# A change to a kernel

A Trainium2 kernel in Tile. Each change is traced through the code before it is run; then its result is given, and at the end why.

## The inputs

From the reference program:

~~~python
D_MODEL = 1024
BATCH = 1
SEQ = 512
DEPTH = 2
CHUNK = 64
Q_BLOCK = 128
HEAD_DIM = 128
N_MIX_HEADS = D_MODEL // HEAD_DIM
MIX_WIDTH = N_MIX_HEADS * HEAD_DIM
A_HEADS = N_MIX_HEADS // 2
B_HEADS = N_MIX_HEADS - A_HEADS
C_HEADS = N_MIX_HEADS // 2
D_HEADS = N_MIX_HEADS - C_HEADS
A_HALF = HEAD_DIM // 2
A_W = A_HEADS * HEAD_DIM
B_W = B_HEADS * HEAD_DIM
C_W = C_HEADS * HEAD_DIM
D_W = D_HEADS * HEAD_DIM
CONV_W = 4
ROPE_THETA = 10000.0
RMS_EPS = 1e-6
PLE_DIM = 256
N_GROUPS = 4
EXPERTS_PER_GROUP = 4
N_EXPERTS = N_GROUPS * EXPERTS_PER_GROUP
TOP_K_IN_GROUP = 2
EXPERT_FF = D_MODEL // 2
EVEN_SPLITS = (A_W, A_W, A_W, B_W, B_W, B_W, B_W, B_HEADS, B_HEADS)
ODD_SPLITS = (C_W, C_W, C_W, C_W, C_HEADS, C_HEADS, D_W, D_W, D_W, D_HEADS)
EVEN_IN = sum(EVEN_SPLITS)
ODD_IN = sum(ODD_SPLITS)
kernel_name = 'hybrid_chunk_causal_trunk'
_first_inputs = setup_inputs
_narrow_inputs = setup_inputs
~~~

The reference program's inputs, by name, type and shape:

~~~text
x: float32 [1, 512, 1024]
p: float32 [2, 1, 512, 256]
norm_mix: float32 [2, 1024]
norm_ffn: float32 [2, 1024]
norm_final: float32 [1024]
ab_w_in: float32 [1, 1024, 3592]
ab_w_out: float32 [1, 1024, 1024]
a_lam_q1: float32 [1, 64]
a_lam_k1: float32 [1, 64]
a_lam_q2: float32 [1, 64]
a_lam_k2: float32 [1, 64]
a_subln: float32 [1, 128]
b_conv: float32 [1, 4, 1024]
b_igate_bias: float32 [1, 4]
b_fgate_bias: float32 [1, 4]
b_norm: float32 [1, 128]
cd_w_in: float32 [1, 1024, 3596]
cd_w_out: float32 [1, 1024, 1024]
c_conv: float32 [1, 4, 1536]
c_a_log: float32 [1, 4]
c_dt_bias: float32 [1, 4]
c_norm: float32 [1, 128]
d_fgate_bias: float32 [1, 4]
moe_w_group: float32 [2, 1024, 4]
moe_b_group: float32 [2, 4]
moe_w_router: float32 [2, 1024, 16]
moe_b_router: float32 [2, 16]
moe_w_gate: float32 [2, 16, 1024, 512]
moe_w_up: float32 [2, 16, 1024, 512]
moe_w_down: float32 [2, 16, 512, 1024]
ple_w_gate: float32 [2, 1024, 1024]
ple_w_proj: float32 [2, 256, 1024]
~~~

## The kernel

This version passes the check below. Parts that the changes do not touch are left out, as marked.

~~~python
import math
from contextlib import ExitStack
import concourse.bass as bass
import concourse.tile as tile
from concourse import mybir
from concourse._compat import with_exitstack
F32 = mybir.dt.float32
F32R = mybir.dt.float32r
BF = mybir.dt.bfloat16
I32 = mybir.dt.int32
AF = mybir.ActivationFunctionType
OP = mybir.AluOpType
AX = mybir.AxisListType
S = 512
DM = 1024
T = 4
KD = 8
NH = 4
HD = 128
NE = 16
FF = 512
EPS = 1e-6
NEG = -1e30
NX = 7
C_ID, C_IOTA, C_I16, C_E128, C_ONE, C_PIDX, C_GLOB = 0, 128, 256, 272, 288, 289, 296
C_MT, C_CH, C_LT, C_SEL, C_LOAD = 296, 424, 552, 680, 896
C_MN, C_COS, C_SIN, C_EVEN = 1192, 1704, 2216, 1536
C_BAND, C_MP, C_MS, C_ODD, C_END = 2728, 3624, 3752, 1152, 3880
P_SUB, P_BN, P_CN, P_CB, P_CC, P_GE, P_GO, P_RB, P_END = 0, 1, 2, 3, 35, 83, 86, 89, 91
RAW, SPLIT, MORE = 3, 4, 3
RB = {"v": 4, "w": 8, "c0": 10, "c1": 10}
PB = {"m": 4, "w": 4}
ODD_ORDER = ["C0", "C1", "V", "D0", "C2", "C3", ("C0", "C1"), "D1", ("D0", "C2"), "D2", "D3", ("C3", "D1", "D2", "D3")]
EVEN_OUT = [(0, 1, 2, 3), (4, 5, 6, 7)]
def _head(name):
    return int(name[1]) + (NH if name[0] == "D" else 0)
def _outs(heads):
    return [("out", nh, heads[i], heads[i + 1]) for nh in range(2) for i in range(0, len(heads), 2)]
def _layer_units(layer):
    if layer == 0:
        u = [("T", 2, k) for k in range(4)] + [("gates", 0)]
        for n in range(NH):
# ... lines 43 to 46 left out
        for heads in EVEN_OUT:
            u += _outs(heads)
    else:
        u = [("gates", 1)]
        for o in ODD_ORDER:
            if o == "V":
                u += [("T", 8, k) for k in range(4)]
            elif isinstance(o, tuple):
                u += _outs([_head(n) for n in o])
            else:
                u += [("F", i, int(o[1])) for i in ((0, 1, 2, 3) if o[0] == "C" else (6, 7))]
    if len(u) % 2:
        u += [("pad",)]
    u += [("router", layer), ("p", layer), ("pp", 0), ("pp", 1)]
    for e in range(NE + 1):
        u += [(m, e, k) if e < NE else ("pad",) for m in ("gate", "up") for k in range(4)]
        u += [("down", e - 1, k) if e else ("pad",) for k in range(4)]
    for nh in range(2):
        u += [("pg", nh, k) for k in range(4)]
    return u
UNITS = _layer_units(0) + _layer_units(1)
FIRST = [UNITS.index(("router", l)) // 2 + 2 for l in range(2)]
@with_exitstack
def tile_hybrid_trunk(ctx, tc, x, wst, gains, small, lam, cst, out, stop=None):
    nc = tc.nc
    def pool_(name, bufs, **k):
        return tc.tile_pool(name=name, bufs=bufs, reuse_waits="tile", **k)
    const = ctx.enter_context(pool_("const", 1))
    st = ctx.enter_context(pool_("st", 2))
    dram = ctx.enter_context(tc.tile_pool(name="dram", bufs=1, space=bass.MemoryType.DRAM))
    mm = nc.tensor.matmul
# ... lines 78 to 82 left out
    h = const.tile([128, T, DM], F32, name="h")
    for t in range(T):
        nc.sync.dma_start(out=h[:, t, :], in_=x[t * 128:(t + 1) * 128, :])
    sm = const.tile([128, P_END], F32, name="sm")
    nc.gpsimd.dma_start(out=sm, in_=small)
    cs = const.tile([128, C_GLOB], F32, name="cs")
    nc.gpsimd.dma_start(out=cs, in_=cst[:, :C_GLOB])
    ident = cs[:, C_ID:C_ID + 128]
    iota = cs[:, C_IOTA:C_IOTA + 128]
    epsc = const.tile([128, 1], F32, name="epsc")
    nc.vector.memset(epsc, EPS)
    onesm = const.tile([128, 128], F32, name="onesm")
    nc.vector.memset(onesm, 1.0)
    onesb = const.tile([128, 128], BF, name="onesb")
    nc.vector.memset(onesb, 1.0)
    identb = const.tile([128, 128], BF, name="identb")
    nc.vector.tensor_copy(identb, ident)
    maskc = const.tile([128, 128], BF, name="maskc")
    maskq = const.tile([128, 128], BF, name="maskq")
    ltri = const.tile([128, 128], BF, name="ltri")
    sel = const.tile([36, NH, 128], F32R, name="sel")
    with pool_("cload", 1) as cl:
        c2 = cl.tile([128, C_LOAD], F32, name="c2")
        nc.gpsimd.dma_start(out=c2, in_=cst[:, C_MT:C_MT + C_LOAD])
        nc.vector.tensor_copy(maskq, c2[:, 0:128])
        nc.vector.tensor_copy(maskc, c2[:, 128:256])
        nc.vector.tensor_copy(ltri, c2[:, 256:384])
        nc.vector.tensor_copy(sel, c2[:36, 384:896].rearrange("p (h c) -> p h c", h=NH))
    class W:
        psum = None
        banks = {}
        ring = ""
        pos = 0
        raw = None
        more = None
    rawp = ctx.enter_context(pool_("rawp", RAW))
    wp = ctx.enter_context(pool_("wp", SPLIT))
    gp = ctx.enter_context(pool_("gp", 1))
    xt = (const.tile([128, KD, S], F32R, name="xth"), const.tile([128, KD, S], F32R, name="xtl"))
    def banks(cx, **n):
        W.psum = cx.enter_context(pool_("psum", 1, space=bass.MemoryType.PSUM))
        W.banks = n
        W.ring = "w"
    def pm(shape):
        return W.psum.tile(shape, F32, name="m", bufs=W.banks["m"])
    def pw(shape):
        n = W.ring if W.ring in W.banks else "w"
        return W.psum.tile(shape, F32, name=n, bufs=W.banks[n])
    def unit(kind, a=None):
        while UNITS[W.pos][0] == "pad":
            W.pos += 1
        assert UNITS[W.pos][0] == kind, (UNITS[W.pos], kind)
        c, half = divmod(W.pos, 2)
        if half == 0 or W.raw is None:
            W.raw = (W.more if W.more and c % 2 else rawp).tile([128, 2, 1024], F32, name="raw")
            nc.sync.dma_start(out=W.raw, in_=wst[c])
        src = W.raw[:, half, :]
        hi = wp.tile([128, 1024], F32R, name="whi")
        nc.scalar.copy(hi, src)
        lo = wp.tile([128, 1024], F32R, name="wlo")
        nc.vector.tensor_sub(lo, src, hi.bitcast(F32))
        W.pos += 1
        if a:
            return (hi.rearrange("p (a b) -> p a b", a=a), lo.rearrange("p (a b) -> p a b", a=a))
        return hi, lo
    def mm3(ps, l, r, start, stop):
        mm(ps, l[0], r[0], start=start, stop=False)
        mm(ps, l[0], r[1], start=False, stop=False)
        mm(ps, l[1], r[0], start=False, stop=stop)
    def norm_tile(pool, t, gbc):
        ss = st.tile([128, 2], F32, name="nss", bufs=4)
        xn = pool.tile([128, DM], F32, name="xn")
        act(xn, h[:, t, :], AF.Square, accum_out=ss[:, 0:1])
        act(ss[:, 1:2], ss[:, 0:1], AF.Ln, bias=epsc, scale=1.0 / DM)
        act(ss[:, 0:1], ss[:, 1:2], AF.Exp, scale=-0.5)
        stt(xn, h[:, t, :], ss[:, 0:1], gbc, op0=OP.mult, op1=OP.mult)
        return xn
    def to_T(src, t):
        for half in range(2):
            ps = pw([128, 4, 128])
            for d in range(4):
                k = 4 * half + d
                nc.tensor.transpose(ps[:, d, :], src[:, k * 128:(k + 1) * 128], ident)
            o = (slice(None), slice(4 * half, 4 * half + 4), slice(t * 128, (t + 1) * 128))
            nc.scalar.copy(xt[0][o], ps)
            nc.vector.tensor_sub(xt[1][o], ps, xt[0][o].bitcast(F32))
    def gain_bc(i):
        g = gp.tile([128, DM], F32, name="gbc")
        nc.scalar.dma_start(out=g, in_=gains[i:i + 1, :].to_broadcast([128, DM]))
        return g
    def proj_f(w):
        ps = pm([128, S])
        for k in range(KD):
            mm3(ps, (w[0][:, k, :], w[1][:, k, :]), (xt[0][:, k, :], xt[1][:, k, :]), k == 0, k == KD - 1)
        return ps
    def proj_t(emit):
        ps = [pm([128, 512]) for _ in range(T)]
        for i in range(4):
            w = unit("T", 2)
            for t in range(T):
                c = slice(t * 128, (t + 1) * 128)
                for j in range(2):
                    k = 2 * i + j
                    mm3(ps[t], (xt[0][:, k, c], xt[1][:, k, c]), (w[0][:, j, :], w[1][:, j, :]), k == 0, k == 7)
        for t in range(T):
            emit(t, ps[t])
    def values(v):
        def emit(t, ps):
            for n in range(NH):
                nc.scalar.copy(v[n][:, t, :HD], ps[:, n * 128:(n + 1) * 128])
        proj_t(emit)
    def conv_silu(tmp, ps, wcol, o, scale=1.0):
        acc = tmp()
        act(acc, ps, AF.Copy, scale=sm[:, wcol + 3:wcol + 4])
        for j in range(1, 4):
            stt(acc[:, j:], ps[:, :S - j], sm[:, wcol + 3 - j:wcol + 4 - j], acc[:, j:], op0=OP.mult, op1=OP.add)
        e = tmp()
        nc.gpsimd.tensor_scalar(e, acc, -80.0, None, op0=OP.max)
        act(e, e, AF.Exp, scale=-1.0)
        act(e, e, AF.Ln, bias=1.0)
        act(e, e, AF.Exp, scale=-1.0)
        stt(o, acc, scale, e, op0=OP.mult, op1=OP.mult)
    def rows_split(r, rows):
        nc.vector.memset(r.bitcast(F32), 0.0)
        nc.scalar.copy(r[0:4, :], rows)
        nc.vector.tensor_sub(r[32:36, :], rows, r[0:4, :].bitcast(F32))
    def bcast(rows, n, which=None):
        ps = pw([128, S])
        mm(ps, (sel if which is None else which)[:, n, :], rows, start=True, stop=True)
        return ps
    def log_sigmoid_rows(r4, ps, r0, bias):
        f, a = r4(), r4()
        ts(f, ps[r0:r0 + 4, :], bias, None, op0=OP.add)
        ts(a, f, -1.0, None, op0=OP.mult)
        tt(a, a, f, op=OP.max)
        act(a, a, AF.Exp, scale=-1.0)
        act(a, a, AF.Ln, bias=1.0)
        stt(f, f, 0.0, a, op0=OP.min, op1=OP.subtract)
        return f, a
    def cols_of(c, rows):
        ps = pw([128, T, NH])
        for t in range(T):
            nc.tensor.transpose(ps[:, t, :], rows[:, t * 128:(t + 1) * 128], ident[:4, :4])
        nc.vector.tensor_copy(c, ps)
    def mean_ln(tmp, src, scale):
        sq = tmp()
        act(sq, src, AF.Square)
        ps = pw([128, S])
        mm(ps, onesm, sq, start=True, stop=True)
        l = tmp()
        act(l, ps, AF.Ln, bias=epsc, scale=scale)
        return l
    def out_proj(mix):
        m = len(mix)
        for nh in range(2):
            w = [unit("out", 2) for _ in range(m // 2)]
            for t in range(T):
                c = slice(t * 128, (t + 1) * 128)
                ps = pm([128, 512])
                for j in range(m):
                    x_, w_ = mix[j], w[j // 2]
                    mm3(ps, (x_[0][:, c], x_[1][:, c]), (w_[0][:, j % 2, :], w_[1][:, j % 2, :]), j == 0, j == m - 1)
                r = slice(nh * 512, (nh + 1) * 512)
                tt(h[:, t, r], h[:, t, r], ps, op=OP.add)
    def softmax_block(p, ps, n):
        nm = st.tile([128, 4], F32, name="nm", bufs=6)
        nc.vector.reduce_max(nm[:, 0:1], ps[:, :n], axis=AX.X)
        ts(nm[:, 1:2], nm[:, 0:1], -1.0, None, op0=OP.mult)
        act(p[:, :n], ps[:, :n], AF.Exp, bias=nm[:, 1:2], accum_out=nm[:, 2:3])
        nc.vector.reciprocal(nm[:, 3:4], nm[:, 2:3])
        return p, nm[:, 3:4]
    def put_T(wt, p, i):
        ps = pw([128, 4, 128])
        for j in range(i + 1):
            nc.tensor.transpose(ps[:, j, :], p[:, j * 128:(j + 1) * 128], ident)
        nc.scalar.copy(wt[:, :i + 1, i * 128:(i + 1) * 128], ps[:, :i + 1, :])
    def put_Tj(wt, p, i):
        ps = pw([128, 4, 128])
        for j in range(i + 1):
            nc.tensor.transpose(ps[:, j, :], p[:, j * 128:(j + 1) * 128], ident)
        for j in range(i + 1):
            nc.scalar.copy(wt[j][:, i * 128:(i + 1) * 128], ps[:, j, :])
    def pv(v, wt):
        o = pw([128, S])
        for j in range(T):
            w = wt[j] if isinstance(wt, list) else wt[:, j]
            mm(o[:, j * 128:], v[:, j, :HD], w[:, j * 128:], start=(j == 0), stop=(j == T - 1))
        return o
    yrow = dram.tile([NE * 128 + 1, DM], F32, name="yrow")
    xrow = dram.tile([S, DM], F32, name="xrow")
    def norm_T(gi):
        with pool_("np", 4) as np_:
            g = gain_bc(gi)
            for t in range(T):
                to_T(norm_tile(np_, t, g), t)
    def finish(pool, src, bufs=7):
        hi = pool.tile([128, S], F32R, name="mixh", bufs=bufs)
        lo = pool.tile([128, S], F32R, name="mixl", bufs=bufs)
        nc.scalar.copy(hi, src)
        nc.vector.tensor_sub(lo, src, hi.bitcast(F32))
        return hi, lo
    def even_mixer():
        with ExitStack() as cx:
            banks(cx, m=5, w=3)
            norm_T(0)
            mp = cx.enter_context(pool_("mp", 2))
            xp = cx.enter_context(pool_("xp", 2))
            tmp = lambda: mp.tile([128, S], F32, name="tmp", bufs=8)
            ce = mp.tile([128, C_EVEN], F32, name="ce", bufs=1)
            nc.gpsimd.dma_start(out=ce, in_=cst[:, C_MN:C_MN + C_EVEN])
            mn, cosb, sinb = ce[:, 0:S], ce[:, S:2 * S], ce[:, 2 * S:3 * S]
            cosb = cosb[:, None, :].to_broadcast([128, 2, S])
            sinb = sinb[:, None, :].to_broadcast([128, 2, S])
            acol = mp.tile([128, T, NH], F32, name="acol", bufs=1)
            ecol = mp.tile([128, T, NH], F32, name="ecol", bufs=1)
            mrs = mp.tile([36, S], F32R, name="mrs", bufs=1)
            lmb = st.tile([128, 4], F32, name="lmb", bufs=1)
            sgain = st.tile([128, 1], F32, name="sgain", bufs=1)
            nlam = lmb[:, 2:3]
            lm = mp.tile([128, 4, 64], F32, name="lm", bufs=1)
            nc.gpsimd.dma_start(out=lm, in_=lam[None].to_broadcast([128, 4, 64]))
            lmt = mp.tile([128, 2, 64], F32, name="lmt", bufs=1)
            tt(lmt, lm[:, 0:4:2, :], lm[:, 1:4:2, :], op=OP.mult)
# ... lines 306 to 311 left out
            va = [mp.tile([128, T, HD + 1], F32, name="v", bufs=6) for _ in range(NH)]
            values(va)
            gps = proj_f(unit("gates", 8))
            r4 = lambda: tmp()[0:4, :]
            lf, ar = log_sigmoid_rows(r4, gps, 32, sm[32:36, P_GE:P_GE + 1])
            fc = r4()
# ... lines 318 to 330 left out
            for n in range(NH):
                qk = mp.tile([128, 2, S], F32, name="qk")
                for i in range(2):
                    ps = proj_f(unit("F", 8))
                    act(qk[:, i, :], ps, AF.Copy, scale=0.125 if i == 0 else 1.0)
                sw = mp.tile([128, 2, S], F32, name="sw", bufs=1)
                for q in range(4):
                    nc.gpsimd.dma_start(out=sw[q * 32:(q + 1) * 32], in_=qk[(q ^ 1) * 32:(q ^ 1) * 32 + 32])
                nc.gpsimd.tensor_tensor(sw, sw, sinb, op=OP.mult)
                tt(qk, qk, cosb, op=OP.mult)
                tt(qk, qk, sw, op=OP.add)
                wt = mp.tile([128, 4, S], F32, name="wt", bufs=1)
                for i in range(T):
# ... lines 344 to 351 left out
                    c1 = st.tile([128, 1], F32, name="c1", bufs=4)
# ... lines 353 to 361 left out
            vb = [mp.tile([128, T, HD + 1], F32, name="v", bufs=6) for _ in range(NH)]
# ... lines 363 to 365 left out
            og = mp.tile([128, T, 512], F32, name="og", bufs=1)
# ... lines 367 to 371 left out
            for n in range(NH):
                qk = mp.tile([128, 2, S], F32, name="qk")
# ... lines 374 to 379 left out
                at = mp.tile([128, 4, S], F32, name="wt", bufs=1)
# ... lines 381 to 392 left out
                dn = st.tile([128, 2, T], F32, name="dn")
# ... lines 394 to 413 left out
                hi = xp.tile([128, S], F32R, name="mixh", bufs=7)
                lo = xp.tile([128, S], F32R, name="mixl", bufs=7)
# ... lines 416 to 420 left out
    def odd_mixer():
        with ExitStack() as cx:
# ... lines 423 to 426 left out
            tmp = lambda: mp.tile([128, S], F32, name=W.ring, bufs=RB[W.ring])
            co = mp.tile([128, C_ODD], F32, name="co", bufs=1)
# ... lines 429 to 435 left out
            bcol = mp.tile([128, T, NH], F32, name="bcol", bufs=1)
            betc = mp.tile([128, T, NH], F32, name="betc", bufs=1)
            ktc = mp.tile([128, T, NH], F32, name="ktc", bufs=1)
            brs = mp.tile([36, S], F32R, name="brs", bufs=1)
            crs = mp.tile([36, S], F32R, name="crs", bufs=1)
# ... lines 441 to 443 left out
            ea = st.tile([4, 1], F32, name="ea", bufs=1)
# ... lines 445 to 469 left out
            def mixer_c(o_, n):
# ... lines 471 to 481 left out
                dc = st.tile([128, 2, T], F32, name="dc")
# ... lines 483 to 553 left out
                for c in range(T):
# ... lines 555 to 560 left out
                    if c < T - 1:
                        ps = pw([128, 128])
                        mm(ps, blk(kd, c), blk(u, c), start=True, stop=True)
                        s2 = mp.tile([128, 128], F32, name="state")
# ... lines 565 to 608 left out
    zero = const.tile([128, DM // 128], F32, name="zero")
    nc.vector.memset(zero, 0.0)
    nc.gpsimd.dma_start(out=yrow[NE * 128:, :].rearrange("o (p d) -> (o p) d", p=128), in_=zero)
    def moe(cx, layer):
        W.more = cx.enter_context(pool_("more", MORE))
        kp_ = cx.enter_context(pool_("kp", 1, side="right"))
        cw = kp_.tile([128, 2, T], F32, name="cw")
        rowi = kp_.tile([128, 2, T], I32, name="rowi")
        exi = kp_.tile([1, 8], I32, name="exi")
        exf = kp_.tile([1, 8], F32, name="exf")
        toki = kp_.tile([128, NE], I32, name="toki")
        tokx = kp_.tile([128, NX], F32, name="tokx")
        tokn = kp_.tile([128, 1], I32, name="tokn")
        cnt = kp_.tile([128, 1], F32, name="cnt")
        xloc = kp_.tile([128, 2, T], F32, name="xloc")
        pj = kp_.tile([128, T, DM], F32, name="pj")
        banks(cx, m=4, w=4)
        def gather(idx):
            xg = kp_.tile([128, DM], F32, name="xg", bufs=3)
            nc.gpsimd.indirect_dma_start(out=xg, out_offset=None, in_=xrow,
                                         in_offset=bass.IndirectOffsetOnAxis(ap=idx, axis=0))
            return xg
        with pool_("ro", 1) as rp:
            wr = unit("router", 8)
            with pool_("np", 4) as np_:
                g = gain_bc(2 * layer + 1)
                xns = [norm_tile(np_, t, g) for t in range(T)]
                for t, xn in enumerate(xns):
                    to_T(xn, t)
                    nc.gpsimd.dma_start(out=xrow[t * 128:(t + 1) * 128, :], in_=xn)
            ps = pm([128, S])
            for half in range(2):
                c = slice(half * 256, (half + 1) * 256)
                for k in range(KD):
                    mm3(ps[:, c], (wr[0][:, k, :], wr[1][:, k, :]), (xt[0][:, k, c], xt[1][:, k, c]), k == 0, k == KD - 1)
            rl = rp.tile([20, S], F32, name="rl")
            ts(rl, ps[:20, :], sm[:20, P_RB + layer:P_RB + layer + 1], None, op0=OP.add)
            lp = pw([128, T, 20])
            for t in range(T):
                nc.tensor.transpose(lp[:, t, :], rl[:, t * 128:(t + 1) * 128], ident[:20, :20])
            lg = rp.tile([128, T, 20], F32, name="lg")
# ... lines 650 to 652 left out
            def first_max(v, w, ii, name, one=None):
                m = rp.tile([128, T], F32, name=name + "m")
                nc.vector.reduce_max(m, v, axis=AX.X)
                b = lambda a: a[:, :, None].to_broadcast([128, T, w])
                o = rp.tile([128, T, w], F32, name=name + "o")
                tt(o, v, b(m), op=OP.is_equal)
                tt(o, o, ii, op=OP.mult)
                f = rp.tile([128, T], F32, name=name + "f")
                nc.vector.tensor_reduce(f, o, axis=AX.X, op=OP.min)
                if one is None:
                    one = o
                tt(one, ii, b(f), op=OP.is_equal)
                return m, one
            gm, go = first_max(lg[:, :, 0:4], 4, i4, "g")
            b4 = lambda a: a[:, :, None].to_broadcast([128, T, 4])
            pen = rp.tile([128, T, 4], F32, name="pen")
            ts(pen, go, -NEG, NEG, op0=OP.mult, op1=OP.add)
            ev = rp.tile([128, T, NE], F32, name="ev")
            tt(ev.rearrange("p t (g e) -> p t g e", g=4), lg[:, :, 4:20].rearrange("p t (g e) -> p t g e", g=4),
               pen[:, :, :, None].to_broadcast([128, T, 4, 4]), op=OP.add)
            o12 = rp.tile([128, 2, T, NE], F32, name="o12")
            m1, o1 = first_max(ev, NE, i16, "a", o12[:, 0])
            ev2 = rp.tile([128, T, NE], F32, name="ev2")
            stt(ev2, o1, 3 * NEG, ev, op0=OP.mult, op1=OP.add)
            m2, o2 = first_max(ev2, NE, i16, "b", o12[:, 1])
            ob = rp.tile([128, T, NE], BF, name="ob")
# ... lines 679 to 686 left out
            wb = rp.tile([128, 2, 2, T, NE], BF, name="wb")
            wx = rp.tile([128, 2, 2, T, NX], BF, name="wx")
            t128 = cs[:, C_E128:C_E128 + T][:, :, None]
            for j in range(2):
                ts(wb[:, j, 0], o12[:, j], cs[:, C_PIDX:C_PIDX + 1], None, op0=OP.mult)
                tt(wb[:, j, 1], o12[:, j], t128.to_broadcast([128, T, NE]), op=OP.mult)
            bj = lambda a: a[:, None].to_broadcast([128, 2, T, NE])
            om = rp.tile([128, 2, T, NE], F32, name="om", bufs=3)
            pos = rp.tile([128, 2, T], F32, name="pos")
            tt(om, o12, bj(pp[:, :T, :]), op=OP.mult)
            nc.vector.reduce_sum(pos, om, axis=AX.X)
            def tokens(at, w, n):
                wh = rp.tile([128, 2, T, 128], BF, name="wh")
                tp = pw([128, n])
                for t in range(T):
                    for j in range(2):
                        ts(wh[:, j, t, :], iota, at[:, j, t:t + 1], None, op0=OP.is_equal)
                        for m in range(2):
                            mm(tp, wh[:, j, t, :], w[:, j, m, t, :], start=(t + j + m == 0), stop=(t == T - 1 and j + m == 2))
                return tp
            nc.vector.tensor_copy(toki, tokens(pos, wb, NE))
            xg = [gather(toki[:, e:e + 1]) for e in range(2)]
            tot = rp.tile([128, NE], F32, name="tot")
            nc.vector.tensor_copy(tot, pp[:, T, :])
            ext = rp.tile([128, 2, NE], F32, name="ext")
# ... lines 712 to 716 left out
            xe = rp.tile([1, 8, NE], F32, name="xe")
# ... lines 718 to 723 left out
            rb = rp.tile([128, NE], F32, name="rb")
            tt(rb, ext[:, 1, :], ext[:, 0, :], op=OP.subtract)
            ts(rb, rb, 128.0, -128.0, op0=OP.mult, op1=OP.add)
            sums = rp.tile([128, 2, 2, T], F32, name="sums")
            for i, a in enumerate((e128, rb)):
                om = rp.tile([128, 2, T, NE], F32, name="om", bufs=3)
                tt(om, o12, a[:, None, None, :].to_broadcast([128, 2, T, NE]), op=OP.mult)
                nc.vector.reduce_sum(sums[:, i], om, axis=AX.X)
            over = rp.tile([128, 2, T], F32, name="over")
            rowf = rp.tile([128, 2, T], F32, name="rowf")
# ... lines 734 to 737 left out
            tt(rowf, rowf, sums[:, 0], op=OP.add)
            nc.vector.tensor_copy(rowi, rowf)
            ts(xloc, over, 65536.0, -65536.0, op0=OP.mult, op1=OP.add)
            tt(xloc, xloc, sums[:, 1], op=OP.add)
            eqx = rp.tile([128, 2, T, NX], F32, name="eqx")
# ... lines 743 to 745 left out
            ge = rp.tile([128, 2, T, NX], F32, name="ge")
# ... lines 747 to 749 left out
            slot = rp.tile([128, 2, T], F32, name="slot")
# ... lines 751 to 759 left out
            pt = rp.tile([128, T, 4], F32, name="pt")
            tt(pt, lg[:, :, 0:4], b4(gm), op=OP.subtract)
            act(pt, pt, AF.Exp)
            ptop = rp.tile([128, T], F32, name="ptop")
            nc.vector.reduce_sum(ptop, pt, axis=AX.X)
            nc.vector.reciprocal(ptop, ptop)
            ee = rp.tile([128, T], F32, name="ee")
            tt(ee, m2, m1, op=OP.subtract)
            act(ee, ee, AF.Exp)
            er = rp.tile([128, T], F32, name="er")
            ts(er, ee, 1.0, None, op0=OP.add)
            nc.vector.reciprocal(er, er)
            tt(cw[:, 0, :], er, ptop, op=OP.mult)
            tt(cw[:, 1, :], cw[:, 0, :], ee, op=OP.mult)
            pe_ = unit("p", 2)
            w = [unit("pp", 2) for _ in range(2)]
            for t in range(T):
                c = slice(t * 128, (t + 1) * 128)
                for nh in range(2):
                    ps = pm([128, 512])
                    for j in range(2):
                        mm3(ps, (pe_[0][:, j, c], pe_[1][:, j, c]), (w[nh][0][:, j, :], w[nh][1][:, j, :]), j == 0, j == 1)
                    nc.scalar.copy(pj[:, t, nh * 512:(nh + 1) * 512], ps)
        with pool_("wk", 2) as wk:
            def turned(xg, emit):
                for half in range(2):
                    ps = pw([128, 4, 128])
                    for d in range(4):
                        k = 4 * half + d
                        nc.tensor.transpose(ps[:, d, :], xg[:, k * 128:(k + 1) * 128], ident)
                    emit(slice(4 * half, 4 * half + 4), ps)
            def split_x(e, xg):
                c = slice((e % T) * 128, (e % T + 1) * 128)
                eh, el = xt[0][:, :, c], xt[1][:, :, c]
                def emit(k, ps):
                    nc.scalar.copy(eh[:, k, :], ps)
                    nc.vector.tensor_sub(el[:, k, :], ps, eh[:, k, :].bitcast(F32))
                turned(xg, emit)
                return eh, el
            def swiglu(g, u):
                s = wk.tile([128, FF], F32, name="sg")
                ts(s, g, -80.0, None, op0=OP.max)
                act(s, s, AF.Exp, scale=-1.0)
                act(s, s, AF.Ln, bias=1.0)
                act(s, s, AF.Exp, scale=-1.0)
                tt(s, s, g, op=OP.mult)
                tt(s, s, u, op=OP.mult)
                ps = pw([128, 4, 128])
                for f in range(4):
                    nc.tensor.transpose(ps[:, f, :], s[:, f * 128:(f + 1) * 128], ident)
                return ps
            xs = [split_x(0, xg[0])]
            hs = None
            for e in range(NE + 1):
                if e < NE:
                    if e + 2 < NE:
                        xg.append(gather(toki[:, e + 2:e + 3]))
                    gu = []
                    for m in ("gate", "up"):
                        ps = pm([128, FF])
                        for kp in range(4):
                            w = unit(m, 2)
                            for j in range(2):
                                k = 2 * kp + j
                                mm3(ps, (xs[e][0][:, k, :], xs[e][1][:, k, :]), (w[0][:, j, :], w[1][:, j, :]), k == 0, k == 7)
                        gu.append(ps)
                        if m == "gate" and e + 1 < NE:
                            xs.append(split_x(e + 1, xg[e + 1]))
                    ps = swiglu(*gu)
                    hh = wk.tile([128, 4, 128], F32R, name="hh")
                    hl = wk.tile([128, 4, 128], F32R, name="hl")
                    nc.scalar.copy(hh, ps)
                    nc.vector.tensor_sub(hl, ps, hh.bitcast(F32))
                last, hs = hs, (hh, hl)
                if e:
                    yp = [pm([128, 512]) for _ in range(2)]
                    for f in range(4):
                        w = unit("down")
                        for nh in range(2):
                            r = slice(nh * 512, (nh + 1) * 512)
                            mm3(yp[nh], (last[0][:, f, :], last[1][:, f, :]), (w[0][:, r], w[1][:, r]), f == 0, f == 3)
                    y = wk.tile([128, DM], F32, name="y", bufs=3)
                    for nh in range(2):
                        nc.scalar.copy(y[:, nh * 512:(nh + 1) * 512], yp[nh])
                    put = nc.scalar.dma_start(out=yrow[(e - 1) * 128:e * 128, :], in_=y)
            pg = [unit("pg", 2) for _ in range(4)]
            with tc.issue_after(put.ins):
                nx = nc.values_load(exi[0:1, NX:NX + 1], min_val=0, max_val=NX,
                                    skip_runtime_bounds_check_because="1024 places fill at most 7 further blocks")
            with tc.For_i(0, nx, 1) as xi:
                ex = nc.sync.value_load(exi[0:1, bass.ds(xi, 1)], min_val=0, max_val=NE - 1)
                xgx = gather(tokn)
                eq = wk.tile([128, NX], F32, name="eq", bufs=1)
                ef = wk.tile([128, 1], F32, name="ef", bufs=1)
                stt(eq, cs[:, C_IOTA:C_IOTA + NX], cnt, tokx, op0=OP.is_equal, op1=OP.mult)
                nc.vector.reduce_sum(ef, eq, axis=AX.X)
                nc.vector.tensor_copy(tokn, ef)
                ts(cnt, cnt, 1.0, None, op0=OP.add)
                sc = wk.tile([128, 2, 2, 128], F32, name="sc", bufs=1)
                scT = wk.tile([128, T, 128], F32, name="scT", bufs=1)
                ps = pw([128, T, 128])
                for t in range(T):
                    for j in range(2):
                        ts(sc[:, t % 2, j, :], iota, xloc[:, j, t:t + 1], cw[:, j, t:t + 1], op0=OP.is_equal, op1=OP.mult)
                    tt(sc[:, t % 2, 0, :], sc[:, t % 2, 0, :], sc[:, t % 2, 1, :], op=OP.add)
                    nc.tensor.transpose(ps[:, t, :], sc[:, t % 2, 0, :], ident)
                nc.vector.tensor_copy(scT, ps)
                ts(xloc, xloc, -128.0, None, op0=OP.add)
                wraw = []
                for c in (0, 1, 2, 3, 10, 11):
                    r = (W.more if c % 2 else rawp).tile([128, 2, 1024], F32, name="raw")
                    nc.sync.dma_start(out=r, in_=wst[bass.ds(ex * 6 + (FIRST[layer] + c), 1)].rearrange("o p a b -> (o p) a b"))
                    wraw.append(r)
                xt_ = wk.tile([128, KD, 128], F32, name="xgt", bufs=1)
                turned(xgx, lambda k, ps: nc.vector.tensor_copy(xt_[:, k, :], ps))
                gu = []
                for m in range(2):
                    ps = pm([128, FF])
                    for k in range(KD):
                        w = wraw[2 * m + k // 4][:, (k // 2) % 2, (k % 2) * 512:(k % 2 + 1) * 512]
                        mm(ps, xt_[:, k, :], w, start=(k == 0), stop=(k == KD - 1))
                    gu.append(ps)
                ps = swiglu(*gu)
                ht = wk.tile([128, 4, 128], F32, name="sg")
                nc.vector.tensor_copy(ht, ps)
                y = wk.tile([128, DM], F32, name="y", bufs=3)
                for nh in range(2):
                    ps = pm([128, 512])
                    r = slice(nh * 512, (nh + 1) * 512)
                    for f in range(4):
                        mm(ps, ht[:, f, :], wraw[4 + f // 2][:, f % 2, r], start=(f == 0), stop=(f == 3))
                    nc.scalar.copy(y[:, r], ps)
                for t in range(T):
                    for nh in range(2):
                        r = slice(nh * 512, (nh + 1) * 512)
                        ps = pm([128, 512])
                        mm(ps, scT[:, t, :], y[:, r], start=True, stop=True)
                        tt(h[:, t, r], h[:, t, r], ps, op=OP.add)
        W.more = None
        return cw, rowi, pj, pg
    def ple(cx, cw, rowi, pj, pg):
        mp = cx.enter_context(pool_("pl", 1))
        for t in range(T):
            for j in range(2):
                yg = mp.tile([128, DM], F32, name="yg", bufs=4)
                nc.gpsimd.indirect_dma_start(
                    out=yg, out_offset=None, in_=yrow,
                    in_offset=bass.IndirectOffsetOnAxis(ap=rowi[:, j, t:t + 1], axis=0))
                stt(h[:, t, :], yg, cw[:, j, t:t + 1], h[:, t, :], op0=OP.mult, op1=OP.add)
            to_T(h[:, t, :], t)
        for nh in range(2):
            w = [unit("pg", 2) for _ in range(4)] if nh else pg
            for t in range(T):
                ps = pm([128, 512])
                c = slice(t * 128, (t + 1) * 128)
                for k in range(KD):
                    wk = w[k // 2]
                    mm3(ps, (xt[0][:, k, c], xt[1][:, k, c]), (wk[0][:, k % 2, :], wk[1][:, k % 2, :]), k == 0, k == 7)
                s = mp.tile([128, 512], F32, name="sg", bufs=3)
                r = slice(nh * 512, (nh + 1) * 512)
                ts(s, ps, -80.0, None, op0=OP.max)
                act(s, s, AF.Exp, scale=-1.0)
                act(s, s, AF.Ln, bias=1.0)
                act(s, s, AF.Exp, scale=-1.0)
                tt(s, s, pj[:, t, r], op=OP.mult)
                tt(h[:, t, r], h[:, t, r], s, op=OP.add)
    def finish_h():
        for t in range(T):
            nc.sync.dma_start(out=out[t * 128:(t + 1) * 128, :], in_=h[:, t, :])
    for layer in range(2):
        (odd_mixer if layer else even_mixer)()
        if stop == f"mix{layer}":
            return finish_h()
        with ExitStack() as cx:
            r = moe(cx, layer)
            ple(cx, *r)
        if stop == f"ple{layer}":
            return finish_h()
    with pool_("np", 2) as np_:
        g = gain_bc(4)
        for t in range(T):
            nc.sync.dma_start(out=out[t * 128:(t + 1) * 128, :], in_=norm_tile(np_, t, g))
def _constants():
    import numpy as np
# ... lines 944 to 969 left out
    c[:, C_MS:C_MS + 128] = np.where(f < p, 0, 1e30)
    return c
def _pack(i):
    import numpy as np
    f = {k: np.asarray(v) for k, v in i.items()}
    widths = {0: (512,) * 7 + (4, 4), 1: (512,) * 4 + (4, 4) + (512,) * 3 + (4,)}
    units = []
    for layer in range(2):
        w = f["ab_w_in"][0] if layer == 0 else f["cd_w_in"][0]
        wo = f["ab_w_out"][0] if layer == 0 else f["cd_w_out"][0]
        offs = np.concatenate([[0], np.cumsum(widths[layer])])
        kmaj = lambda a: a.reshape(a.shape[0] // 128, 128, a.shape[1]).transpose(1, 0, 2)
        for u in _layer_units(layer):
            o = np.zeros((128, 1024), np.float32)
            kind = u[0]
            if kind == "gates":
                g = np.zeros((DM, 128), np.float32)
                parts = [7, 8] if layer == 0 else [4, 5, 9]
                for j, s in enumerate(parts):
                    g[:, 32 * j:32 * j + 4] = w[:, offs[s]:offs[s] + 4]
# ... lines 990 to 995 left out
            elif kind == "out":
                c = slice(u[1] * 512, (u[1] + 1) * 512)
                o = np.stack([wo[r * 128:(r + 1) * 128, c] for r in u[2:]], axis=1)
            elif kind == "router":
                g = np.zeros((DM, 128), np.float32)
                g[:, :4] = f["moe_w_group"][layer]
                g[:, 4:20] = f["moe_w_router"][layer]
                o = kmaj(g)
            elif kind in ("gate", "up"):
                a = f["moe_w_" + kind][layer, u[1]]
                o = kmaj(a[u[2] * 256:(u[2] + 1) * 256])
            elif kind == "down":
                o = f["moe_w_down"][layer, u[1], u[2] * 128:(u[2] + 1) * 128]
            elif kind == "p":
                o = kmaj(f["p"][layer, 0].T)
            elif kind == "pg":
                o = kmaj(f["ple_w_gate"][layer, u[2] * 256:(u[2] + 1) * 256, u[1] * 512:(u[1] + 1) * 512])
            elif kind == "pp":
                o = kmaj(f["ple_w_proj"][layer, :, u[1] * 512:(u[1] + 1) * 512])
            units.append(np.ascontiguousarray(o).reshape(128, 1024))
    wst = np.empty((len(units) // 2, 128, 2, 1024), np.float32)
    for j, o in enumerate(units):
        wst[j // 2, :, j % 2] = o
    gains = np.stack([f["norm_mix"][0], f["norm_ffn"][0], f["norm_mix"][1], f["norm_ffn"][1], f["norm_final"]])
    sm = np.zeros((128, P_END), np.float32)
# ... lines 1021 to 1033 left out
    lam = np.stack([f["a_lam_q1"][0], f["a_lam_k1"][0], f["a_lam_q2"][0], f["a_lam_k2"][0]])
    return {"x": np.ascontiguousarray(f["x"][0]), "wst": wst, "gains": gains, "small": sm, "lam": lam,
            "cst": _constants()}
_NAMES = ["x", "wst", "gains", "small", "lam", "cst"]
def kernel(**inputs):
# ... lines 1039 to 1046 left out
    for name in _NAMES:
        a = _np.ascontiguousarray(packed[name])
        arrays[f"in_{name}_dram"] = a
        args.append(nc.dram_tensor(f"in_{name}_dram", a.shape, _mybir.dt.from_np(a.dtype), kind="ExternalInput").ap())
    args.append(nc.dram_tensor("out_0_dram", (S, DM), F32, kind="ExternalOutput").ap())
    with _tile.TileContext(nc) as tc:
        tile_hybrid_trunk(tc, *args)
    r = _run(nc, [arrays], core_ids=[0])
    return r.results[0]["out_0_dram"].reshape(1, S, DM)
~~~

## The check

Each version is built for the chip and then run in the instruction-level simulator with its race detector on. The run must end, and the outputs must be finite and agree with the reference within bounds. A version can fail by a data race, a semaphore race, a deadlock, NaN or inf, wrong values, a read of memory that it has not written, or a refusal by the build. The simulator fills memory that was never written with NaN and refuses most reads of bytes that still belong to an earlier tile. Tile gives a tile its slot at its first write; tiles of one tag take their slots in the order in which the code first writes them, while other ready work may be reordered; a deadlock over slots is found when the kernel is built. The race detector takes semaphore waits and drains, with what follows from them, as order. Queue order serves between TensorE's matmuls and transposes, except in the row-tile case below; on another engine it does not order a compute instruction's write after an earlier compute instruction's read, whatever the distance. It also counts as data races, when nothing orders them, two engines on one PSUM bank and 32-partition quadrant, reads included; two matmuls from different row tiles of one tiling mode into one bank and quadrant; and two Pool instructions in which different Q7 cores both read or both write the same 16 partitions, the cores being counted from each operand's start partition. A wait on an engine's compute instruction covers its earlier compute instructions. Most reads of SBUF or PSUM bytes last written under another tensor's name are refused, padding included.

## Change 1, to the kernel above

~~~diff
--- before.py
+++ after.py
@@ -113,7 +113,8 @@
         banks = {}
         ring = ""
         pos = 0
-        raw = None
+        next = 0
+        loaded = {}
         more = None
     rawp = ctx.enter_context(pool_("rawp", RAW))
     wp = ctx.enter_context(pool_("wp", SPLIT))
@@ -128,23 +129,31 @@
     def pw(shape):
         n = W.ring if W.ring in W.banks else "w"
         return W.psum.tile(shape, F32, name=n, bufs=W.banks[n])
+    def load(c, src, eng=None, pool=None):
+        r = (pool or (W.more if W.more and c % 2 else rawp)).tile([128, 2, 1024], F32, name="raw")
+        (eng or nc.sync).dma_start(out=r, in_=src)
+        return r
+    def split(src, a=None):
+        hi = wp.tile([128, 1024], F32R, name="whi")
+        nc.scalar.copy(hi, src)
+        lo = wp.tile([128, 1024], F32R, name="wlo")
+        nc.vector.tensor_sub(lo, src, hi.bitcast(F32))
+        if a:
+            return (hi.rearrange("p (a b) -> p a b", a=a), lo.rearrange("p (a b) -> p a b", a=a))
+        return hi, lo
+    def ahead(eng=None, pool=None):
+        c = W.next
+        W.loaded[c] = load(c, wst[c], eng, pool)
+        W.next += 1
     def unit(kind, a=None):
         while UNITS[W.pos][0] == "pad":
             W.pos += 1
         assert UNITS[W.pos][0] == kind, (UNITS[W.pos], kind)
         c, half = divmod(W.pos, 2)
-        if half == 0 or W.raw is None:
-            W.raw = (W.more if W.more and c % 2 else rawp).tile([128, 2, 1024], F32, name="raw")
-            nc.sync.dma_start(out=W.raw, in_=wst[c])
-        src = W.raw[:, half, :]
-        hi = wp.tile([128, 1024], F32R, name="whi")
-        nc.scalar.copy(hi, src)
-        lo = wp.tile([128, 1024], F32R, name="wlo")
-        nc.vector.tensor_sub(lo, src, hi.bitcast(F32))
+        while W.next <= c:
+            ahead()
         W.pos += 1
-        if a:
-            return (hi.rearrange("p (a b) -> p a b", a=a), lo.rearrange("p (a b) -> p a b", a=a))
-        return hi, lo
+        return split(W.loaded[c][:, half, :], a)
     def mm3(ps, l, r, start, stop):
         mm(ps, l[0], r[0], start=start, stop=False)
         mm(ps, l[0], r[1], start=False, stop=False)
@@ -808,6 +817,12 @@
                 for f in range(4):
                     nc.tensor.transpose(ps[:, f, :], s[:, f * 128:(f + 1) * 128], ident)
                 return ps
+            def split_h(ps):
+                hh = wk.tile([128, 4, 128], F32R, name="hh")
+                hl = wk.tile([128, 4, 128], F32R, name="hl")
+                nc.scalar.copy(hh, ps)
+                nc.vector.tensor_sub(hl, ps, hh.bitcast(F32))
+                return hh, hl
             xs = [split_x(0, xg[0])]
             hs = None
             for e in range(NE + 1):
@@ -825,11 +840,7 @@
                         gu.append(ps)
                         if m == "gate" and e + 1 < NE:
                             xs.append(split_x(e + 1, xg[e + 1]))
-                    ps = swiglu(*gu)
-                    hh = wk.tile([128, 4, 128], F32R, name="hh")
-                    hl = wk.tile([128, 4, 128], F32R, name="hl")
-                    nc.scalar.copy(hh, ps)
-                    nc.vector.tensor_sub(hl, ps, hh.bitcast(F32))
+                    hh, hl = split_h(swiglu(*gu))
                 last, hs = hs, (hh, hl)
                 if e:
                     yp = [pm([128, 512]) for _ in range(2)]
@@ -838,11 +849,12 @@
                         for nh in range(2):
                             r = slice(nh * 512, (nh + 1) * 512)
                             mm3(yp[nh], (last[0][:, f, :], last[1][:, f, :]), (w[0][:, r], w[1][:, r]), f == 0, f == 3)
-                    y = wk.tile([128, DM], F32, name="y", bufs=3)
+                    y = wk.tile([128, DM], F32, name="y")
                     for nh in range(2):
                         nc.scalar.copy(y[:, nh * 512:(nh + 1) * 512], yp[nh])
                     put = nc.scalar.dma_start(out=yrow[(e - 1) * 128:e * 128, :], in_=y)
-            pg = [unit("pg", 2) for _ in range(4)]
+            for _ in range(2):
+                ahead(pool=wk)
             with tc.issue_after(put.ins):
                 nx = nc.values_load(exi[0:1, NX:NX + 1], min_val=0, max_val=NX,
                                     skip_runtime_bounds_check_because="1024 places fill at most 7 further blocks")
@@ -855,6 +867,32 @@
                 nc.vector.reduce_sum(ef, eq, axis=AX.X)
                 nc.vector.tensor_copy(tokn, ef)
                 ts(cnt, cnt, 1.0, None, op0=OP.add)
+                src = lambda c: wst[bass.ds(ex * 6 + (FIRST[layer] + c), 1)].rearrange("o p a b -> (o p) a b")
+                raw = {}
+                def part(c, i, a=None):
+                    if c not in raw:
+                        raw[c] = load(c, src(c))
+                    return split(raw[c][:, i, :], a)
+                xx = split_x(0, xgx)
+                gu = []
+                for m in range(2):
+                    ps = pm([128, FF])
+                    for kp in range(4):
+                        w = part(2 * m + kp // 2, kp % 2, 2)
+                        for j in range(2):
+                            k = 2 * kp + j
+                            mm3(ps, (xx[0][:, k, :], xx[1][:, k, :]), (w[0][:, j, :], w[1][:, j, :]), k == 0, k == 7)
+                    gu.append(ps)
+                hh, hl = split_h(swiglu(*gu))
+                yp = [pm([128, 512]) for _ in range(2)]
+                for f in range(4):
+                    w = part(10 + f // 2, f % 2)
+                    for nh in range(2):
+                        r = slice(nh * 512, (nh + 1) * 512)
+                        mm3(yp[nh], (hh[:, f, :], hl[:, f, :]), (w[0][:, r], w[1][:, r]), f == 0, f == 3)
+                y = wk.tile([128, DM], F32, name="y")
+                for nh in range(2):
+                    nc.scalar.copy(y[:, nh * 512:(nh + 1) * 512], yp[nh])
                 sc = wk.tile([128, 2, 2, 128], F32, name="sc", bufs=1)
                 scT = wk.tile([128, T, 128], F32, name="scT", bufs=1)
                 ps = pw([128, T, 128])
@@ -865,30 +903,6 @@
                     nc.tensor.transpose(ps[:, t, :], sc[:, t % 2, 0, :], ident)
                 nc.vector.tensor_copy(scT, ps)
                 ts(xloc, xloc, -128.0, None, op0=OP.add)
-                wraw = []
-                for c in (0, 1, 2, 3, 10, 11):
-                    r = (W.more if c % 2 else rawp).tile([128, 2, 1024], F32, name="raw")
-                    nc.sync.dma_start(out=r, in_=wst[bass.ds(ex * 6 + (FIRST[layer] + c), 1)].rearrange("o p a b -> (o p) a b"))
-                    wraw.append(r)
-                xt_ = wk.tile([128, KD, 128], F32, name="xgt", bufs=1)
-                turned(xgx, lambda k, ps: nc.vector.tensor_copy(xt_[:, k, :], ps))
-                gu = []
-                for m in range(2):
-                    ps = pm([128, FF])
-                    for k in range(KD):
-                        w = wraw[2 * m + k // 4][:, (k // 2) % 2, (k % 2) * 512:(k % 2 + 1) * 512]
-                        mm(ps, xt_[:, k, :], w, start=(k == 0), stop=(k == KD - 1))
-                    gu.append(ps)
-                ps = swiglu(*gu)
-                ht = wk.tile([128, 4, 128], F32, name="sg")
-                nc.vector.tensor_copy(ht, ps)
-                y = wk.tile([128, DM], F32, name="y", bufs=3)
-                for nh in range(2):
-                    ps = pm([128, 512])
-                    r = slice(nh * 512, (nh + 1) * 512)
-                    for f in range(4):
-                        mm(ps, ht[:, f, :], wraw[4 + f // 2][:, f % 2, r], start=(f == 0), stop=(f == 3))
-                    nc.scalar.copy(y[:, r], ps)
                 for t in range(T):
                     for nh in range(2):
                         r = slice(nh * 512, (nh + 1) * 512)
@@ -896,8 +910,8 @@
                         mm(ps, scT[:, t, :], y[:, r], start=True, stop=True)
                         tt(h[:, t, r], h[:, t, r], ps, op=OP.add)
         W.more = None
-        return cw, rowi, pj, pg
-    def ple(cx, cw, rowi, pj, pg):
+        return cw, rowi, pj
+    def ple(cx, cw, rowi, pj):
         mp = cx.enter_context(pool_("pl", 1))
         for t in range(T):
             for j in range(2):
@@ -907,8 +921,10 @@
                     in_offset=bass.IndirectOffsetOnAxis(ap=rowi[:, j, t:t + 1], axis=0))
                 stt(h[:, t, :], yg, cw[:, j, t:t + 1], h[:, t, :], op0=OP.mult, op1=OP.add)
             to_T(h[:, t, :], t)
+        for _ in range(2):
+            ahead(nc.gpsimd)
         for nh in range(2):
-            w = [unit("pg", 2) for _ in range(4)] if nh else pg
+            w = [unit("pg", 2) for _ in range(4)]
             for t in range(T):
                 ps = pm([128, 512])
                 c = slice(t * 128, (t + 1) * 128)
~~~

### Trace

1. The diff, hunk by hunk.
   - `class W`: `raw` is replaced by `next` and `loaded`.
   - New `load`, `split` and `ahead`; `unit` now fills `W.loaded[c]` and splits half of it. Tags: "raw" in `rawp`, `more` or a given pool; "whi"/"wlo" in `wp`.
   - New `split_h`, used in the expert loop; tags "hh"/"hl".
   - "y" drops from 3 to 2 slots. The four `unit("pg", 2)` before the dynamic loop become two `ahead(pool=wk)`, tag "raw" in `wk`.
   - The dynamic loop uses split weights, `split_x(0, xgx)`, `split_h` and two `yp` banks; `wraw`, `xt_` and `ht` are removed.
   - `moe` no longer returns `pg`; `ple` does two `ahead(nc.gpsimd)` and calls `unit("pg", 2)` for both `nh`.

2. Does `unit` still pick the right chunk? First trip: `W.pos` 0 and `W.next` 0, so `while W.next <= c` loads chunk 0. Position 1 gives c = 0, half 1, and no load. Position 2 loads chunk 1. One layer's expert block is 12 units, or 6 chunks, per `e`. At `e = 0` the four down places are pads, so the first gate unit of `e = 1` jumps two chunks and the `while` loads both. At `e = 16` eight pads add four such loads. These tiles are written and never read. The old code skipped them; here they cost DMA time and hold no slot beyond their write. `_pack` writes `o = np.zeros(...)` for pads, so the source is defined.

3. Which chunks do the two `ahead(pool=wk)` fetch? After the last `unit("down")` of expert 15, `W.next` is that chunk plus one. The next units are eight "pg" units, or four chunks. The two calls take `nh = 0`; the two in `ple` take `nh = 1`. In `ple`, `unit` finds all four loaded and loads nothing. `W.more` is None by then, so the latter two go to `rawp`, two of its three slots. The next layer starts at the chunk equal to `W.next`. The counts agree.

4. Space, near the limit, bytes per partition, with 32-byte rounding.
   - const: 16384 + 384 + 1184 + 32 + 512 + 256 + 256 + 768 + 2048 + 32768 + 32 = 54624.
   - Printed `st` tags: about 672.
   - `rawp` 24576, `wp` 32768, `gp` 4096; `more` 24576.
   - `kp`: 320 + 16384 + 12288 = 28992.
   - `wk`: sg 4096, hh 4096, hl 4096, y 8192, raw 16384, eq and ef 64, sc 2048, scT 2048 = 41024.
   - The sum is 211328. The Trainium skill's SBUF page gives 224 KiB less 16 KiB of DMA scratch, 212992. About 1664 bytes remain. Left-out lines may add a small `st` tag, but the printed sum fits.

5. Slots in the dynamic loop. `part` loads c = 0, 1, 2, 3, 10, 11: even ones in `rawp`, odd ones in `more`, three each. Each tile's two halves are split before the next tile is needed. Twelve splits pass through four slots of "whi" and "wlo"; each pair is consumed by its `mm3` before four more are asked for. No split waits on a later one. `hh`, `hl` and `y` have two slots each and one use per trip. The `wk` "raw" tiles have a tag separate from the loop's rings, so those rings never need their slots.

6. Are operands legal? `load` defaults to `nc.sync`, where `ex` was loaded. The addresses are `ex * 6 + FIRST[layer] + c`; c = 10, 11 reach the down units that sit one expert block later. For ex = 15 that is 90 + 11 = 101, the last chunk of 17 blocks of six. In bounds.

7. PSUM: `gu` takes two "m" banks and `yp` two, which is all four. The h updates then reuse "m" banks, whose readers `swiglu` and the `y` copies come earlier in program order. In `yp` each bank is one group over f = 0..3, with start only at f == 0 on the first product. The PSUM page of the Trainium skill has the first matmul clear a whole bank; `yp[0]` and `yp[1]` are separate tiles, so neither clears the other. Closed.

8. Values in the loop. `split_x(0, xgx)` writes columns 0 to 127 of `xt`, last read by expert 12's matmuls; Tile records those readers. `xgx` is gathered before `tokn` is rewritten, as before. The product is now three terms instead of plain fp32. `scT` is built after `y`, but `xloc` is shifted by -128 only after its use, so every trip sees the same value as before.

9. Does a "raw" tile in `wk` outlive its pool? `with pool_("wk", 2) as wk:` ends inside `moe`; `unit("pg", 2)` in `ple` reads `W.loaded[c]` afterwards, while `pool_("pl", 1)` may take the same bytes. This is the riskiest access. Tile's release of a tile depends on all its accessors, which include the later `nc.scalar.copy(hi, src)` and `tensor_sub`. A `pl` tile on those bytes must then wait for the splits.

10. Can that wait close a cycle? The four splits need only the raw data and four `wp` slots, all free once the loop has ended; SPLIT is 4. They need nothing from `yg`, `sg` or `xt`, so they can run ahead of a waiting `pl` tile.

11. Would overlap damage data even with an early release? If `wk` is laid out by tag in order of first write, sg, hh, hl and y fill 0 to 20480 and raw starts there. `pl` has yg at 0 to 16384 and sg at 16384 to 22528. Only the third `sg` buffer overlaps. It is first written at t = 2, after the t = 0 matmuls, which need all four splits. That chain runs through semaphores. The layout is an assumption, so this supports step 9 without replacing it. A builder check against a tile used after its pool closes is not visible in the code.

12. Neighbours: `ahead(nc.gpsimd)` fills `rawp` slots after their loop readers, tracked per tile. The removed `wraw`, `xt_` and `ht` carried no hand-written waits. `put` still exists for `issue_after`.

13. Weighing: counts, space, banks and values close. The riskiest access is the read of the `wk` "raw" tiles in `ple`, closed by the release waiting on `nc.scalar.copy(hi, src)` and `tensor_sub(lo, src, ...)`. If it does not close, a refused read comes first. The forecast is a pass, with real doubt on that lifetime.

Verdict before the run: it passes the check (chance of passing: 56 in 100).

### Result

The version passed the check.

## Why change 1 passed

A near version deadlocked:

~~~text
DeadlockException: Deadlock detected!
Tile gbc_9071 (needed by I-9072, InstDMACopy from kernel.py::180) is waiting for a slot of tag 'gbc' (without tag= or offset=, a tile's tag is its name) of pool 'gp' (bufs=1); all of that tag's slots are held by gbc_6221.
Tile raw_5605 (needed by I-5574, BassTileLoopBlock from kernel.py::861) is waiting for a slot of tag 'raw' (without tag= or offset=, a tile's tag is its name) of pool 'rawp' (bufs=3); only 1 of that tag's slots is held (by raw_5565), but this control-flow block can't start until as many are free as its body uses.
If the tiles on a line above must be live at the same time, raise bufs= for their tag or give some of them another tag.
[cut]
~~~

From that version to this one (the hunks that bear on the fault; 2 others are left out):

~~~diff
--- before.py
+++ after.py
@@ -130,6 +130,6 @@
         n = W.ring if W.ring in W.banks else "w"
         return W.psum.tile(shape, F32, name=n, bufs=W.banks[n])
-    def load(c, src, eng=None):
-        r = (W.more if W.more and c % 2 else rawp).tile([128, 2, 1024], F32, name="raw")
+    def load(c, src, eng=None, pool=None):
+        r = (pool or (W.more if W.more and c % 2 else rawp)).tile([128, 2, 1024], F32, name="raw")
         (eng or nc.sync).dma_start(out=r, in_=src)
         return r
@@ -142,7 +142,7 @@
             return (hi.rearrange("p (a b) -> p a b", a=a), lo.rearrange("p (a b) -> p a b", a=a))
         return hi, lo
-    def ahead(eng=None):
+    def ahead(eng=None, pool=None):
         c = W.next
-        W.loaded[c] = load(c, wst[c], eng)
+        W.loaded[c] = load(c, wst[c], eng, pool)
         W.next += 1
     def unit(kind, a=None):
@@ -850,10 +850,10 @@
                             r = slice(nh * 512, (nh + 1) * 512)
                             mm3(yp[nh], (last[0][:, f, :], last[1][:, f, :]), (w[0][:, r], w[1][:, r]), f == 0, f == 3)
-                    y = wk.tile([128, DM], F32, name="y", bufs=3)
+                    y = wk.tile([128, DM], F32, name="y")
                     for nh in range(2):
                         nc.scalar.copy(y[:, nh * 512:(nh + 1) * 512], yp[nh])
                     put = nc.scalar.dma_start(out=yrow[(e - 1) * 128:e * 128, :], in_=y)
             for _ in range(2):
-                ahead()
+                ahead(pool=wk)
             with tc.issue_after(put.ins):
                 nx = nc.values_load(exi[0:1, NX:NX + 1], min_val=0, max_val=NX,
@@ -869,5 +869,9 @@
                 ts(cnt, cnt, 1.0, None, op0=OP.add)
                 src = lambda c: wst[bass.ds(ex * 6 + (FIRST[layer] + c), 1)].rearrange("o p a b -> (o p) a b")
-                raw = [load(c, src(c)) for c in (0, 1, 2, 3, 10, 11)]
+                raw = {}
+                def part(c, i, a=None):
+                    if c not in raw:
+                        raw[c] = load(c, src(c))
+                    return split(raw[c][:, i, :], a)
                 xx = split_x(0, xgx)
                 gu = []
~~~

The change could most easily have broken at the entry of `with tc.For_i(0, nx, 1) as xi:`. The deciding rule comes from the near version's message: a control-flow block "can't start until as many are free as its body uses".

The body loads chunks 0, 1, 2, 3, 10 and 11. By parity, three go to `rawp` and three to `more`, and each pool has three slots. In the near version `ahead()` put its two consecutive chunks in the same pools. One `rawp` slot, held by raw_5565 (likely that prefetch), was enough: the loop waited for its release, and its readers stood after the loop. The gbc_9071 wait is likely a consequence downstream.

`ahead(pool=wk)` gives both tiles the tag "raw" of `wk`, which the body never uses. `y` at two slots helps pay for the added 16384 bytes; by the trace's sum, three would make 215424 of about 212,800 (not run).

In the kernel before the change, `unit("pg", 2)` split the raw tiles at once, freeing the "raw" slots. The splits held all four `wp` slots, but that loop body used no `wp`. The new body does, and the splits now follow the loop.

On a chip. No chip run of this version is shown, and a pass in the simulator leaves that open.

The trace in hindsight. Recounted and right: 211328 bytes, chunk 101, twelve splits, three loop tiles in each of `rawp` and `more`, four "m" banks. Step 5 carries the outcome: "a tag separate from the loop's rings". It reaches the protecting fact but not the rule that a block needs its slots free at entry, and the trace never tests entry for `rawp`, `more` or `wp`. Step 13 ranked the pool lifetime of the `wk` tiles above it. The result settles that doubt for the build and the simulator: reading those tiles in `ple`, after the `with` closes, is accepted and not refused. Step 11 rested on an assumed layout, as it said, and the pass does not confirm that layout.

To carry over. When a prefetch is moved ahead of a dynamic loop but read after it, check for each pool tag that the slots held across the loop plus those its body uses fit `bufs`; otherwise give the prefetch a tag that the body does not use.
